# Two transformer blocks with latent, dilated and gated attention layers

A Trainium2 kernel in raw Bass, and a series of changes to it. Each change is traced through the code, then its result is given.

Weights stream through a ring of `raw` buffers, and each slot outside `WHOLE` is split by ScalarE into a high part in `whi` and by VectorE into a low part in `wlo`, three buffers of each. `gemm` walks the slots and issues three matmuls per tile on an operand pair such as `XH`, `XL` and the split weights into a pair of the PSUM banks `G`; slots in `WHOLE` multiply `FT` by the unsplit weights. Attention, transposes and norms are generators in `quick` and `slow`, which `pump` and `pump_ready` advance between slots. Ordering between engines is explicit: `Engine.mark` increments the engine's semaphore and returns a token, and `Engine.wait` waits for tokens, skipping any that is `None`.

## The inputs

The reference program's inputs, by name, type and shape:

~~~text
x: float32 [1, 256, 2048]
c: float32 [1, 2048]
positions: int32 [1, 256]
w_ada: float32 [1, 2048, 6144]
b_ada: float32 [1, 6144]
g_pre: float32 [1, 2048]
g_post: float32 [1, 2048]
w_in: float32 [1, 2048, 20032]
g_kv: float32 [1, 512]
w_kv_b: float32 [1, 512, 4096]
w_mla_proj: float32 [1, 2048, 2048]
w_dil_proj: float32 [1, 1024, 2048]
w_o: float32 [1, 2048, 2048]
p_2: float32 [2, 1, 256, 256]
positions_2: int32 [1, 256]
w_in_a_2: float32 [1, 2048, 6224]
w_out_a_2: float32 [1, 2048, 2048]
w_q_b_2: float32 [1, 2048, 4096]
w_kv_b_2: float32 [2048, 4096]
w_out_b_2: float32 [1, 2048, 2048]
ln_g_2: float32 [2, 2048]
ln_b_2: float32 [2, 2048]
w_ple_2: float32 [2, 256, 2048]
w_ple_gate_2: float32 [2, 2048, 2048]
~~~

## The kernel

This version passes the check below. Parts that the changes do not touch are left out, as marked.

~~~python
from contextlib import ExitStack
from collections import deque
import numpy as np
import concourse.bass as bass
from concourse import mybir
F32 = mybir.dt.float32
F32R = mybir.dt.float32r
I32 = mybir.dt.int32
ALU = mybir.AluOpType
ACT = mybir.ActivationFunctionType
AX = mybir.AxisListType.X
T = 256
D = 2048
KT = D // 128
NEG = -1e30
EPS = 1e-6
LN_EPS = 1e-5
ALPHA = 4 ** 0.25
INV_2PI = float(np.float32(1.0 / (2.0 * np.pi)))
MAGIC = 12582912.0
PI_A = 6.28125
PI_B = float(np.float32(np.round((2.0 * np.pi - PI_A) * 2.0 ** 22) / 2.0 ** 22))
PI_C = float(np.float32(2.0 * np.pi - PI_A - PI_B))
NRAW = 5
MORE = 6
NSPL = 3
AHEAD = NSPL - 1
SLACK = 0.2
BACKLOG = 2.0
STEPS = 3
R_MLA = (0, 32)
R_DIL = (32, 16)
R_A = (48, 64)
R_IDX = (112, 32)
NFREQ = 144
def inverse_frequencies():
    f = np.float32
    def first(r):
        e = np.arange(0, r, 2, dtype=f) / f(r)
        return (f(1.0) / np.power(f(500000.0), e)).astype(f)
    def second(half):
        e = -np.arange(half, dtype=f) / f(half)
        return np.power(f(10000.0), e).astype(f)
    return np.concatenate([first(64), first(32), second(64), second(32)])[None, :].astype(f)
def mask_table():
    q = np.arange(T)[:, None]
    k = np.arange(T)[None, :]
    rel = q - k
    causal = rel >= 0
    kinds = [causal, causal & (rel <= 128), causal & (rel % 4 == 0), causal & (rel % 16 == 0), rel > 0]
    m = np.stack([np.where(v, 0.0, NEG).astype(np.float32) for v in kinds], axis=0)
    return np.ascontiguousarray(np.concatenate([m[:, 0:128, 0:128], m[:, 128:, :]], axis=2).transpose(1, 0, 2))
Q0, KV0, ZM0, DQ0, ZD0, GM0, GD0 = 0, 3072, 3648, 5696, 14912, 15936, 17984
GATE0 = 10
STARTED = (2, 0, 3, 1, 4, 5, 6, 7, 8, 9, GATE0)
RESIDENT = (0, 1)
PARTIAL = (9, 2, 3, 4, 5, GATE0, 6, 7, 8)
WHOLE = frozenset([0, 1, *range(12, 22, 2), *range(24, 66, 4)])
GROUPS = ((0, 2), (2, 4), (4, 8), (8, 12))
SOURCES = {"w_in": ("w_in", 0), "w_ada": ("w_ada", 0), "w_kv_b": ("w_kv_b", 0), "w_mla": ("w_mla_proj", 0),
# ... lines 61 to 64 left out
def weight_plan():
    plan = []
    def plan_chunk(w, c0, n, nkt, k0=0):
        for k in range(k0, k0 + nkt, 2):
            plan.append(("w", w, c0, n, k))
    def plan_gemm(seq):
        for w, c0, n, nkt in seq:
            plan_chunk(w, c0, n, nkt)
    def dil_seq(u):
        seq = []
        for g in range(3):
            for part in range(3):
                seq.append(("w_in", DQ0 + 3072 * part + (g * 8 + 4 * u) * 128, 512, KT))
        seq.append(("w_in", ZD0 + 512 * u, 512, KT))
        return seq
    def mla_seq(m):
        return ([("w_in", ZM0 + 512 * m, 512, KT)] + [("w_in", Q0 + 384 * (2 * m + p), 384, KT) for p in range(2)]
                + [("w_kv_b", 512 * (2 * m + p), 512, 4) for p in range(2)])
    seq = dil_seq(0)
    opened = seq + mla_seq(0)[:1]
    def modulation(j):
        return [("ada", "w_ada", base + 128 * j, 512, k) for k in (0, 8) for base in (2048, 0)]
# ... lines 87 to 113 left out
    def ple_seq(layer):
        seq = []
        for c in range(4):
            seq += [(f"w_ple{layer}", 512 * c, 512, 2), (f"w_pg{layer}", 512 * c, 512, KT)]
        return seq
    def out_seq(w):
        for k0, n in ((0, 12), (12, 4)):
            for c in range(2):
                plan_chunk(w, 512 * c, 512, n, k0)
        plan_gemm([(w, 512 * c, 512, KT) for c in (2, 3)])
# ... lines 124 to 144 left out
    def __init__(self, eng, sem, base=0.0, per=0.0, lag=0.0):
        self.eng = eng
        self.sem = sem
        self.n = 0
        self.seen = {}
        self.base, self.per, self.lag = base, per, lag
        self.at = 0.0
    def busy(self, us):
        self.at += us
    def wait(self, *tokens):
        for t in tokens:
            if t is None:
                continue
            if isinstance(t, list):
                self.wait(*t)
                continue
            sem, value = t
            self.at = max(self.at, self.due.get((sem.name, value), 0.0))
            if self.seen.get(sem.name, 0) < value:
                self.seen[sem.name] = value
                self.eng.wait_ge(sem, value)
    def mark(self, ins):
        self.n += 1
        ins.then_inc(self.sem, 1)
        if self.per:
            free = 1
            for step, count in ins.ins.outs[0].ap[1:]:
                free *= count
            self.busy(self.base + self.per * free)
        self.due[(self.sem.name, self.n)] = self.at + self.lag
        return (self.sem, self.n)
def due_at(tokens):
    at = 0.0
    for t in tokens:
        if t is not None:
            at = max(at, due_at(t) if isinstance(t, list) else Engine.due.get((t[0].name, t[1]), 0.0))
    return at
AFTER_QUICK = "quick"
class Bank:
    def __init__(self, t):
        self.t = t
        self.free = []
def first_and_second_block(nc, i, out):
    ctx = ExitStack()
    with ctx:
        def sem(name):
            return ctx.enter_context(nc.semaphore(name))
        def sb(name, shape, dt=F32, stack=ctx):
            return stack.enter_context(nc.sbuf_tensor(name, shape, dt))
        Engine.due.clear()
        PE = Engine(nc.tensor, sem("s_pe"), lag=0.3)
        AC = Engine(nc.scalar, sem("s_act"), 0.18, 0.85e-3, 0.1)
        VE = Engine(nc.vector, sem("s_dve"), 0.14, 1.05e-3, 0.1)
        GP = Engine(nc.gpsimd, sem("s_pool"), 0.2, 3.4e-3, 0.1)
        SP = Engine(nc.sync, sem("s_sp"))
        dma_sems = {}
        def load(e, name, dst, src):
            s = sem("d_" + name)
            dma_sems[name] = s
            e.eng.dma_start(dst, src).then_inc(s, 16)
            return (s, 16)
        G = [Bank(ctx.enter_context(nc.psum_tensor(f"G{n}", [128, 512], F32))) for n in range(4)]
        A = [Bank(ctx.enter_context(nc.psum_tensor(f"A{n}", [128, 512], F32))) for n in range(4)]
# ... lines 208 to 211 left out
        XH = sb("XH", [128, KT, T], F32R)
        XL = sb("XL", [128, KT, T], F32R)
        FT = sb("FT", [128, KT, T])
        ident = sb("ident", [128, 128])
        ones = sb("ones", [128, 128])
        masks = sb("masks", [128, 4, 384])
        cosT = sb("cosT", [128, 2, NFREQ])
        sinT = sb("sinT", [128, 2, NFREQ])
        small = sb("small", [128, 64])
        nat = [sb(f"nat{n}", [128, 2, 512]) for n in range(2)]
        plan = weight_plan()
        place = [0]
        for kind, w, c0, cols, k in plan:
            place.append(place[-1] + 256 * cols)
        N = len(plan)
        n_open = next(n for n in range(N) if plan[n][4] == 12 and plan[n][0] == "w")
        home, before, uses = [], [], []
        held = {}
        for n in range(N):
            b = n % (NRAW + MORE) if n < n_open else n % NRAW
            home.append(b)
            before.append(held.get(b, (None, 0))[0])
            uses.append(held.get(b, (None, 0))[1] + 1)
            held[b] = (n, uses[n])
        def in_raw(n):
            return raw[home[n]]
        wslots = [n for n in range(N) if plan[n][0] == "w"]
        order = {n: k for k, n in enumerate(wslots)}
        loaded = [None] * N
        raw_free = [None] * N
        split_done = [None] * len(wslots)
        mm_done = [None] * len(wslots)
        state = {"dma": 0, "split": 0, "use": 0}
        def emit_loads():
            while state["dma"] < N:
                n = state["dma"]
                kind, w, c0, cols, k = plan[n]
                if before[n] is not None:
                    if raw_free[before[n]] is None:
                        return
                    SP.wait(raw_free[before[n]])
                done = (raw_sem[home[n]], 16 * uses[n])
                src = i["weights"][place[n]:place[n + 1]].rearrange("(p n) -> p n", p=128)
                nc.sync.dma_start(in_raw(n)[:, 0:2 * cols], src).then_inc(done[0], 16)
                loaded[n] = done
                SP.busy(cols / 340.0)
                Engine.due[(done[0].name, done[1])] = SP.at + 2.0
                state["dma"] += 1
        ada = {}
        def emit_modulation(n):
            kind, w, c0, cols, k = plan[n]
            f = c0 // 128
            r = in_raw(n)[:, :]
            VE.wait(loaded[n], ada["c"][k // 8], ada.get(("t", f)))
            t = VE.mark(nc.vector.tensor_tensor_reduce(
                r, r, ada["cs"][:, 128 * k:128 * k + 1024], 1.0,
                ada["b"][:, f:f + 1] if k == 0 else ada["half"][:, f:f + 1], ALU.mult, ALU.add,
                (ada["half"] if k == 0 else ada["mod"])[:, f:f + 1]))
            ada[("t", f)] = t
            raw_free[n] = [t]
        def emit_gate(n):
            kind, w, c0, cols, k = plan[n]
            VE.wait(loaded[n], ada.get("room"))
            a0 = c0 - 4096
            dst = ada["gate"][:, a0:a0 + 512]
            for kk in range(2):
                r = in_raw(n)[:, 512 * kk:512 * kk + 512]
                cc = csil[:, k + kk:k + kk + 1]
                if k + kk == 0:
                    t = VE.mark(nc.vector.tensor_scalar(dst, r, cc, None, ALU.mult))
                else:
                    VE.wait(ada[("t", c0)])
                    t = VE.mark(nc.vector.scalar_tensor_tensor(out=dst, in0=r, scalar=cc, in1=dst,
                                                               op0=ALU.mult, op1=ALU.add))
                ada[("t", c0)] = t
            raw_free[n] = [t]
            ada["gate_done"] = t
        def emit_splits(upto, most=10 ** 9):
            while state["split"] < min(N, most):
                n = state["split"]
                kind, w, c0, cols, k = plan[n]
                if loaded[n] is None:
                    return
                if kind == "ada":
                    emit_modulation(n)
                elif kind == "gate":
                    if "gate" not in ada:
                        return
                    emit_gate(n)
                else:
                    s = order[n]
                    if s > upto:
                        return
                    if s in WHOLE:
                        state["split"] += 1
                        continue
                    h, l = whi[s % NSPL], wlo[s % NSPL]
                    r = in_raw(n)
                    AC.wait(loaded[n], mm_done[s - NSPL] if s >= NSPL else None)
                    th = AC.mark(nc.scalar.activation(h[:, 0:2 * cols], r[:, 0:2 * cols], ACT.Copy))
                    VE.wait(th)
                    tl = VE.mark(nc.vector.tensor_tensor(l[:, 0:2 * cols], r[:, 0:2 * cols],
                                                         h[:, 0:2 * cols].bitcast(F32), ALU.subtract))
                    split_done[s] = tl
                    raw_free[n] = [tl]
                state["split"] += 1
                emit_loads()
        quick = deque()
        slow = deque()
        wants = {}
        def step(q):
            try:
                wants[id(q[0])] = next(q[0])
            except StopIteration:
                wants.pop(id(q[0]), None)
                q.popleft()
        def may_go(q):
            w = wants.get(id(q[0]))
            if w == AFTER_QUICK:
                return not quick
            return w is None or due_at(w) <= PE.at + SLACK
        def pump(n=1, only=None):
            for _ in range(n):
                q = only if only is not None else (quick or slow)
                if not q:
                    return
                step(q)
        def pump_ready():
            for _ in range(STEPS):
                if max(AC.at, VE.at) > PE.at + BACKLOG:
                    return
                for q in (quick, slow):
                    if q and may_go(q):
                        step(q)
                        break
                else:
                    return
        def drain(*queues):
            for q in queues:
                while q:
                    pump(1, q)
        def drain_all():
            while quick or slow:
                pump()
        gsel = [0]
        def next_pair():
            pair = [G[2 * gsel[0]], G[2 * gsel[0] + 1]]
            gsel[0] ^= 1
            return pair
        x_read = [None] * KT
        def gemm_slot(pair, cols, k0, nkt, xh, xl, ready, start=0, look=0):
            s = state["use"]
            n = wslots[s]
            assert plan[n][3] == cols and plan[n][4] == k0
            emit_splits(s + AHEAD)
            PE.wait(loaded[n] if s in WHOLE else split_done[s])
            for k in range(k0, min(k0 + 2 + look, nkt)):
                while ready[k] is None:
                    pump()
            for kk in range(2):
                k = k0 + kk
                PE.wait(whole_ready[k] if s in WHOLE else ready[k])
                for hf in range(2):
                    o = pair[hf].t[:, 0:cols]
                    if s in WHOLE:
                        ins = nc.tensor.matmul(o, FT[:, k, hf * 128:(hf + 1) * 128],
                                               in_raw(n)[:, kk * cols:(kk + 1) * cols],
                                               start=(k == start), stop=(k == nkt - 1))
                        continue
                    h = xh[:, k, hf * 128:(hf + 1) * 128]
                    l = xl[:, k, hf * 128:(hf + 1) * 128]
                    wh = whi[s % NSPL][:, kk * cols:(kk + 1) * cols]
                    wl = wlo[s % NSPL][:, kk * cols:(kk + 1) * cols]
                    nc.tensor.matmul(o, h, wh, start=(k == start), stop=False)
                    nc.tensor.matmul(o, h, wl, start=False, stop=False)
                    ins = nc.tensor.matmul(o, l, wh, start=False, stop=(k == nkt - 1))
            PE.busy(12 * (cols + 32) / 2400.0)
            t = PE.mark(ins)
            mm_done[s] = t
            if xh is XH:
                x_read[k0] = t
            if s in WHOLE:
                raw_free[n] = [t]
                emit_loads()
            state["use"] += 1
            pump_ready()
            return t
        def gemm(cols, nkt, xh, xl, ready, start=0, look=0, steps=None):
            pair = next_pair()
            PE.wait(pair[0].free, pair[1].free)
            for k0 in range(start, nkt, 2):
                if steps is not None:
                    next(steps, None)
                t = gemm_slot(pair, cols, k0, nkt, xh, xl, ready, start, look)
            return pair, t
        free = {}
        def act_copy(dst, src, waits, func=ACT.Copy, **kw):
            AC.wait(*waits)
            return AC.mark(nc.scalar.activation(dst, src, func, **kw))
        def to_nat(buf, pair, t, cols, key, func=ACT.Copy, acc=None, **kw):
            toks = []
            if acc is not None:
                for hf in range(2):
                    VE.wait(t, free.get(key))
                    toks.append(VE.mark(nc.vector.tensor_tensor(buf[:, hf, 0:cols], pair[hf].t[:, 0:cols],
                                                                acc[:, hf, :], ALU.add)))
                    pair[hf].free = [toks[-1]]
                return toks
            for hf in range(2):
                tk = act_copy(buf[:, hf, 0:cols], pair[hf].t[:, 0:cols], [t, free.get(key)], func, **kw)
                pair[hf].free = [tk]
                toks.append(tk)
            return toks
        rbuf = [None, None]
        def rope(dst, src, heads, dim, off, freqs, tok, hf):
# ... lines 427 to 432 left out
            s = sinT[:, hf, f0:f0 + r][:, None, :].to_broadcast([128, heads, r])
            GP.wait(tok, tables, free.get(("r", hf)))
            t1 = GP.mark(nc.gpsimd.tensor_tensor(ta, x, c, ALU.mult))
            VE.wait(tok, tables, free.get(("r", hf)))
            VE.mark(nc.vector.tensor_tensor(tb[:, :, 0, :], x[:, :, 1, :], s, ALU.mult))
            t2 = VE.mark(nc.vector.tensor_tensor(tb[:, :, 1, :], x[:, :, 0, :], s, ALU.mult))
# ... lines 439 to 444 left out
        def transposes(bank, srcs, waits):
            PE.wait(bank.free, *waits)
            for n, a in enumerate(srcs):
                ins = nc.tensor.transpose(bank.t[0:a.shape[1], 128 * n:128 * n + 128], a, ident[:, :])
            PE.busy(0.11 * len(srcs))
            return PE.mark(ins)
        def split_out(dh, dl, src, bank, t, waits):
            th = act_copy(dh, src, [t, *waits])
            VE.wait(th)
            tl = VE.mark(nc.vector.tensor_tensor(dl, src, dh.bitcast(F32), ALU.subtract))
            if bank is not None:
                bank.free = [tl]
            return tl
        def bank4(b, n):
            return b.t[:, 0:128 * n].rearrange("p (h n) -> p h n", h=n)
        pd = ExitStack()
        dil = sb("dil", [128, 9216], F32, pd)
        p0 = ExitStack()
        kept = sb("kept", [128, len(PARTIAL), 2, 512], F32, p0)
        raw += [sb(f"raw{NRAW + n}", [128, 1024], F32, p0) for n in range(MORE)]
        posi = sb("posi", [128, 4], I32, p0)
        posf = sb("posf", [128, 4], F32, p0)
        part = [kept[:, n] for n in range(len(PARTIAL))]
        sqx = dil[:, 0:4096].rearrange("p (k t) -> p k t", k=KT)
        cs = dil[:, 4096:6144]
        rst = dil[:, 6656:6912]
        ang = dil[:, 6912:7200].rearrange("p (h f) -> p h f", h=2)
# ... lines 472 to 475 left out
        mods = dil[:, 7712:7744]
        crow = kept[0:1, 0:2].rearrange("p a h n -> p (a h n)")
        csil = small[:, 0:16]
        ada.update(cs=cs, b=cols_[:, 0:32], half=halves, mod=mods)
        t_on = GP.mark(nc.gpsimd.memset(ones[:, :], 1.0))
        d_c = load(AC, "c", crow, i["c"][0:1, :])
        d_cols = load(AC, "cols", cols_, i["cols"][:, 0:48])
        d_x = [load(SP, f"xt{n}", FT[:, 4 * n:4 * n + 4, :], i["xT"][:, 4 * n:4 * n + 4, :]) for n in range(4)]
        emit_loads()
        def mask_of(kind, qb, nk):
            return masks[:, kind, 128 * qb:128 * qb + nk]
        PE.wait(d_c, t_on)
        t_cs = []
        t_sum = None
        for n in range(4):
            c_read = PE.mark(nc.tensor.matmul(A[n].t[:, :], ones[0:1, :], crow[:, 512 * n:512 * n + 512],
                                              start=True, stop=True))
            t_cs.append(act_copy(cs[:, 512 * n:512 * n + 512], A[n].t[:, :], [c_read], ACT.Silu))
            A[n].free = [t_cs[-1]]
            s4 = slice(4 * n, 4 * n + 4)
            t_sq = act_copy(sqx[:, s4, :], FT[:, s4, :], [d_x[n]], ACT.Square)
            if n:
                GP.wait(t_sq, t_sum)
                t_sum = GP.mark(nc.gpsimd.tensor_tensor(sqx[:, 0:4, :], sqx[:, 0:4, :], sqx[:, s4, :], ALU.add))
            else:
                t_sum = t_sq
        ada["c"] = [[t_cs[1], d_cols], [t_cs[3], d_cols]]
        t = t_sum
        PE.wait(t)
        for k in range(4):
            ins = nc.tensor.matmul(G[3].t[:, 0:T], ones[:, :], sqx[:, k, :], start=(k == 0), stop=(k == 3))
        t_ss = PE.mark(ins)
        emit_splits(-1, 4)
        VE.wait(t_ss)
        t = VE.mark(nc.vector.tensor_scalar(rst, G[3].t[:, 0:T], 1.0 / D, EPS, ALU.mult, ALU.add))
        G[3].free = [t]
        t = act_copy(rst, rst, [t], ACT.Sqrt)
        emit_splits(-1, 6)
        VE.wait(t)
        t_r = VE.mark(nc.vector.reciprocal(rst, rst))
        ready = [None] * KT
        whole_ready = [None] * KT
        first = [G[0:2], G[2:4]]
        part_tok = [[[c_read], [c_read]] for _ in PARTIAL]
        def operand_rows(lo, hi):
            tm = []
            scale = small[:, 40 + lo:40 + hi]
            VE.wait(d_cols, *[ada[("t", f)] for k in range(lo, hi) for f in (k, 16 + k)])
            t_sc = VE.mark(nc.vector.scalar_tensor_tensor(out=scale, in0=mods[:, 16 + lo:16 + hi], scalar=1.0,
                                                          in1=cols_[:, 32 + lo:32 + hi], op0=ALU.add, op1=ALU.mult))
            for k in range(lo, hi):
                h = FT[:, k, :]
# ... lines 528 to 530 left out
            for k in range(lo, hi):
                h = FT[:, k, :]
                whole_ready[k] = act_copy(h, h, [tm[k - lo]], ACT.Identity, bias=mods[:, k:k + 1])
            for k in range(lo, hi):
                h = FT[:, k, :]
# ... lines 536 to 571 left out
        def later_loads():
            d_csil = load(AC, "csil", csil, i["cols"][:, 48:64])
            d_id = load(AC, "id", ident[:, :], i["ident"])
            d_mask = load(AC, "mask", masks[:, :, :], i["masks"][:, 0:4, :])
            AC.wait(d_csil)
            return AC.mark(nc.scalar.activation(csil, csil, ACT.Silu)), d_id, d_mask
# ... lines 578 to 615 left out
        def rstd(dst, ssum, tmp, n, eps, waits):
            VE.wait(*waits)
            a = VE.mark(nc.vector.tensor_scalar(tmp, ssum, 1.0 / n, eps, ALU.mult, ALU.add))
            b = act_copy(tmp, tmp, [a], ACT.Sqrt)
            VE.wait(b)
            return VE.mark(nc.vector.reciprocal(dst, tmp))
        def head_rows(*args):
            for _ in head_steps(*args):
                pass
        def head_steps(dst, srcs, key, waits, done, banks):
            for n in range(0, len(srcs), 4):
# ... lines 627 to 634 left out
                else:
                    VE.wait(t, free.get(key))
                    tk = VE.mark(nc.vector.tensor_copy(dst(n, m), src))
                b.free = [tk]
# ... lines 639 to 641 left out
        def put_heads(on, t, tile0):
            for p, b in ((0, A[2]), (1, A[3])):
# ... lines 644 to 649 left out
                else:
                    VE.wait(tt_, free.get("F"))
                    tk = VE.mark(nc.vector.tensor_copy(dst, src))
                b.free = [tk]
# ... lines 654 to 656 left out
        def score_place(qb, h):
            if qb == 0:
                return A[0], h * 128, h * 128
            return (A[1], A[3])[h // 2], (h % 2) * 256, 512 + h * 256
# ... lines 661 to 699 left out
        def attention(scores, v, scale, mask, gate, tile0, waits, release, buf):
# ... lines 701 to 704 left out
            for n, (qb, h) in enumerate([(a, b) for a in range(2) for b in range(4)]):
                nk = 128 * (qb + 1)
                bk, o, so = score_place(qb, h)
                VE.wait(toks[0 if qb == 0 else 1 + h // 2], free.get("S"), d_mask, *waits)
                t = VE.mark(nc.vector.tensor_tensor_reduce(S[:, so:so + nk], bk.t[:, o:o + nk], mask(qb, nk),
                                                           1.0, -3e38, ALU.add, ALU.max, st[:, n:n + 1]))
# ... lines 711 to 729 left out
                for h in range(4):
                    n = 4 * qb + h
                    t = VE.mark(nc.vector.scalar_tensor_tensor(
                        out=on[:, qb, h * 128:(h + 1) * 128], in0=A[qb].t[:, h * 128:(h + 1) * 128],
                        scalar=st[:, 24 + n:25 + n], in1=gate(h, qb), op0=ALU.mult, op1=ALU.mult))
                A[qb].free = [t]
            release.append(t)
            yield [t, *A[2].free, *A[3].free]
            put_heads(on, t, tile0)
        p0.close()
        BH = sb("BH", [128, 8, T], F32R, pd)
        BL = sb("BL", [128, 8, T], F32R, pd)
        dqT = dil[:, 0:3072].rearrange("p (g h t) -> p g h t", g=3, h=4)
        dkT = dil[:, 3072:6144].rearrange("p (g h t) -> p g h t", g=3, h=4)
        dV = dil[:, 6144:9216].rearrange("p (g q n) -> p g q n", g=3, q=2)
        p1 = ExitStack()
        mqT = sb("mqT", [128, 6, T], F32, p1)
        mkT = sb("mkT", [128, 4, T], F32, p1)
        mV = sb("mV", [128, 2, 512], F32, p1)
        mG = [sb(f"mG{n}", [128, 2, 512], F32, p1) for n in range(2)]
        rbuf[0] = [sb(f"ra{n}", [128, 128], F32, p1) for n in range(2)]
        rbuf[1] = [sb(f"rb{n}", [128, 128], F32, p1) for n in range(2)]
        S_ = sb("S_", [128, 1536], F32, p1)
        PT_ = sb("PT_", [128, 1536], F32, p1)
        st_ = sb("st_", [128, 32], F32, p1)
        CH = sb("CH", [128, 4, T], F32R, p1)
        CL = sb("CL", [128, 4, T], F32R, p1)
# ... lines 757 to 762 left out
        def nat_done(n, tokens):
            nat_free[n] = tokens
            nat_busy[n] = False
        def next_nat():
            nsel[0] = (nsel[0] + 1) % 2
            while nat_busy[nsel[0]]:
                pump()
            nat_busy[nsel[0]] = True
            free["nat"] = nat_free[nsel[0]]
            return nat[nsel[0]], nsel[0]
        def nat_chunk(pair, t, cols, acc=None):
            b, n = next_nat()
            return b, n, to_nat(b, pair, t, cols, "nat", acc=acc)
        def heads4(b, hf):
            return b[:, hf, :].rearrange("p (h d) -> p h d", h=4)
# ... lines 778 to 790 left out
        def copy_rows(b, n, toks, dst, key):
            yield toks
            done = []
            d = dst[:, :, :].rearrange("p h t -> p (h t)")
            yield from head_steps(lambda m, c: d[:, m * 128:(m + c) * 128],
                      [b[:, hf, h * 128:(h + 1) * 128] for h in range(4) for hf in range(2)], key, toks, done, [A[2]])
            nat_done(n, (PE.sem, PE.n))
            ready_tok[key] = done
# ... lines 799 to 802 left out
        def dil_task(u, waits, release):
# ... lines 804 to 807 left out
            for h in range(4):
# ... lines 809 to 818 left out
                yield [ts]
                VE.wait(ts, free.get("S"), d_mask)
                for bk, so, w, g0, ng, m0 in ((A[0], 0, 128, 1, 3, 0), (A[1], 384, 256, 1, 2, 128),
                                              (A[3], 896, 256, 3, 1, 128)):
# ... lines 823 to 988 left out
            def scores(h, q, nk):
                p = h // 2
                return [(mqT[:, 3 * p + h % 2, q], mkT[:, h, 0:nk]), (mqT[:, 3 * p + 2, q], kz[:, h % 2, 0:nk])]
# ... lines 992 to 1031 left out
        GL = [dil[:, 4096 * n:4096 * n + 4096].rearrange("p (q n) -> p q n", q=2) for n in range(2)]
        gl_t = [[None] * 4, [None] * 4]
        gl_free = [list(rel)]
        def gate_chunk(g, c, steps=None):
            pair, t = gemm(512, KT, XH, XL, ready, steps=steps)
            gl_t[g][c] = []
            for hf in range(2):
                tk = act_copy(GL[g][:, hf, 512 * c:512 * c + 512], pair[hf].t[:, :], [t, *gl_free], ACT.Sigmoid)
                pair[hf].free = [tk]
                gl_t[g][c].append(tk)
            return t
# ... lines 1043 to 1049 left out
        GG = sb("GG", [128, D], F32, px)
# ... lines 1051 to 1060 left out
        def gate_task():
            t2 = None
            for c in range(4):
                PE.wait(A[3].free, ada["gate_done"], t_on)
                t = PE.mark(nc.tensor.matmul(A[3].t[:, :], ones[:, :], accg[:, 512 * c:512 * c + 512],
                                             start=True, stop=True))
# ... lines 1067 to 1074 left out
            rest["GG"] = t2
        def behind(steps, count):
            yield
            for _ in range(count):
                next(steps)
                yield
        def rows_to_x(r, lo=0, hi=KT):
            for k in range(lo, hi, 2):
                AC.wait(x_read[k], *ft_tok[k], *ft_tok[k + 1])
                th = AC.mark(nc.scalar.activation(XH[:, k:k + 2, :], FT[:, k:k + 2, :], ACT.Copy))
                VE.wait(th, x_read[k])
                tl = VE.mark(nc.vector.tensor_tensor(XL[:, k:k + 2, :], FT[:, k:k + 2, :],
                                                     XH[:, k:k + 2, :].bitcast(F32), ALU.subtract))
                r[k] = r[k + 1] = tl
                free["F"] = tl
                yield
# ... lines 1091 to 1097 left out
        for c in range(4):
            pair, t = gemm(512, KT, XH, XL, ready, steps=steps)
            for hf in range(2):
# ... lines 1101 to 1104 left out
                gl_t[0][c][hf] = tk
        x_used = t
        quick.append(gate_task())
        def x_from_nat(src, c, toks, r):
            for k in range(4 * c, 4 * c + 4, 2):
                b = A[(k // 2) % 4]
                yield [*toks, *b.free]
                t = transposes(b, [src[:, hf, (k + j) * 128:(k + j + 1) * 128] for j in range(2) for hf in range(2)],
                               toks)
                tk = split_out(XH[:, k:k + 2, :], XL[:, k:k + 2, :], b.t[:, :].rearrange("p (k n) -> p k n", k=2),
                               b, t, [x_used])
                r[k] = r[k + 1] = tk
        bready = [bt_tok[k] for k in range(8)]
        nready = [None] * KT
        for c in range(4):
            pair, t = gemm(512, 8, BH, BL, bready)
            toks = []
            for hf in range(2):
                d0 = GL[0][:, hf, 512 * c:512 * c + 512]
                d1 = GL[1][:, hf, 512 * c:512 * c + 512]
                VE.wait(t, *gl_t[1][c])
                tk = VE.mark(nc.vector.tensor_tensor(d1, pair[hf].t[:, :], d1, ALU.mult))
                pair[hf].free = [tk]
                VE.wait(tk, gl_t[0][c][hf])
                toks.append(VE.mark(nc.vector.tensor_tensor(d0, d0, d1, ALU.add)))
            quick.append(x_from_nat(GL[0], c, toks, nready))
        b_used = t
        ready = nready
        OUTn = GL[1]
        ss = small[:, 0:8]
        for c in range(4):
            pair, t = gemm(512, KT, XH, XL, ready)
            for hf in range(2):
                dst = OUTn[:, hf, 512 * c:512 * c + 512]
                ts = act_copy(sq[:, :], pair[hf].t[:, :], [t, free.get("sq")], ACT.Square,
                              accum_out=small[:, 4 * hf + c:4 * hf + c + 1])
                free["sq"] = ts
                VE.wait(ts, *gl_t[1][c], toks[1], rest["GG"])
                tk = VE.mark(nc.vector.tensor_tensor(dst, pair[hf].t[:, :], GG[:, 512 * c:512 * c + 512], ALU.mult))
                pair[hf].free = [tk]
        x_used = t
        VE.wait(ts)
        for hf in range(2):
            t = VE.mark(nc.vector.tensor_reduce(small[:, 8 + hf:9 + hf], small[:, 4 * hf:4 * hf + 4], AX, ALU.add))
        tr_ = rstd(small[:, 18:20], small[:, 8:10], small[:, 20:22], D, EPS, [t])
        drain_all()
        VE.wait(tr_, rest["GG"], d_x2)
        nready = [None] * KT
        def x1_part(c):
            s = slice(512 * c, 512 * c + 512)
            return [VE.mark(nc.vector.scalar_tensor_tensor(
                out=Xn[:, hf, s], in0=OUTn[:, hf, s], scalar=small[:, 18 + hf:19 + hf], in1=Xn[:, hf, s],
                op0=ALU.mult, op1=ALU.add)) for hf in range(2)]
        def new_x(part_of, r):
            toks = part_of(0)
            later = part_of(1)
            yield
            for c in range(4):
                if c in (1, 2):
                    later = part_of(c + 1)
                yield from x_from_nat(Xn, c, toks, r)
                toks = later
# ... lines 1167 to 1186 left out
        CP = sb("CP", [128, 3072], F32, p3)
        C2 = CP[:, 0:1536]
        PT2 = CP[:, 1536:3072]
        LB = CP[:, 0:D]
        PL = CP[:, D:3072].rearrange("p (q n) -> p q n", q=2)
# ... lines 1192 to 1195 left out
        LG = GG
# ... lines 1197 to 1208 left out
        def p_task():
            yield [d_pp]
            for layer in range(2):
                t = transposes(A[2], [p_sb[:, 2 * layer + hf, k * 128:(k + 1) * 128]
                                      for k in range(2) for hf in range(2)], [d_pp])
                tk = split_out(BH[:, 2 * layer:2 * layer + 2, :], BL[:, 2 * layer:2 * layer + 2, :],
                               A[2].t[:, :].rearrange("p (k n) -> p k n", k=2), A[2], t, [b_used])
                pready[layer] = [tk, tk]
            free["E"] = t
# ... lines 1218 to 1250 left out
        def topk_task():
            yield AFTER_QUICK
            rfree = [None, None]
            for qb in range(2):
# ... lines 1255 to 1257 left out
                for g in range(0, 16, per):
# ... lines 1259 to 1267 left out
                    R = S2[:, 512 * m:512 * m + 512]
# ... lines 1269 to 1301 left out
        def qi_chunk(c, pair, t):
            b, n, toks = nat_chunk(pair, t, (384, 384, 336)[c])
            quick.append(qi_task(c, b, n, toks))
            return b, n, toks
# ... lines 1306 to 1317 left out
        def att_a(c, tg, rel):
            yield AFTER_QUICK
            yield from attention(
                lambda h, q, nk: [(qTa[:, h, q], kTa[:, c, 0:nk])],
                lambda h, kb: Va[:, kb, c * 128:(c + 1) * 128], 128 ** -0.5,
                lambda qb, nk: pen[:, 128 * qb:128 * qb + nk], lambda h, qb: Gd[c % 2][:, qb, h * 128:(h + 1) * 128], 4 * c,
                [*ready_tok["qa"], *ready_tok["ka"], *ready_tok["va"], *tg, ready_tok["pen0"],
                 ready_tok["pen1"]], rel, buf2)
# ... lines 1326 to 1340 left out
        def rest_of_rows(steps):
            drain_all()
            yield from steps
        def layer_norm(layer, ready, steps):
# ... lines 1345 to 1385 left out
            def centred(c, hf):
                s = slice(512 * c, 512 * c + 512)
                d = Xn[:, hf, s]
                return VE.mark(nc.vector.scalar_tensor_tensor(out=d, in0=d, scalar=mv[:, hf, 0:1], in1=LG[:, s],
                                                              op0=ALU.subtract, op1=ALU.mult))
# ... lines 1391 to 1397 left out
            def norm_part(c):
                s = slice(512 * c, 512 * c + 512)
                toks = [None, None]
                for hf in (1, 0):
                    d = Xn[:, hf, s]
                    if c and hf:
                        t = act_copy(d, d, [t_st], ACT.Identity, bias=small[:, 58 + hf:59 + hf],
                                     scale=small[:, 56 + hf:57 + hf])
                        GP.wait(*ln_loaded)
                        for other, op in ((LG, ALU.mult), (LB, ALU.add)):
                            GP.wait(t)
                            t = GP.mark(nc.gpsimd.tensor_tensor(d, d, other[:, s], op))
                    else:
                        VE.wait(early[hf] if c == 0 else centred(c, hf))
                        t = VE.mark(nc.vector.scalar_tensor_tensor(
                            out=d, in0=d, scalar=small[:, 56 + hf:57 + hf], in1=LB[:, s], op0=ALU.mult, op1=ALU.add))
                    toks[hf] = t
                ln_tok[c] = toks
                if c == 3 and layer == 0:
                    GP.wait(*toks)
                    ln_loaded[:] = [load(GP, "lg1", LG[:, :], i["ln_g_2"][1:2, :].to_broadcast([128, D]))]
                return toks
            steps = new_x(norm_part, r)
            next(steps)
            quick.append(steps)
            return r
        ln_tok = [None] * 4
        def ple(layer, ready, last):
            nonlocal x_used
            outs = []
            for c in range(4):
                pair, t = gemm(512, 2, BH[:, 2 * layer:2 * layer + 2, :], BL[:, 2 * layer:2 * layer + 2, :],
                               pready[layer])
                b = PL
                free["pl"] = [free.get("PT"), free.get("pl_used")]
                toks = to_nat(b, pair, t, 512, "pl")
                trail = None
                if not last and c == 3:
                    drain_all()
                    r = [None] * KT
                    steps = rows_to_x(r)
                    trail = behind(steps, 4)
                pair, t = gemm(512, KT, XH, XL, ready, look=2 if c == 0 else 0, steps=trail)
                free["ga"] = [*grel[0], *grel[1], free.get("ga_used")]
                sg = to_nat(Ga, pair, t, 512, "ga", ACT.Sigmoid)
                tx = []
                for hf in range(2):
                    VE.wait(sg[hf], toks[hf], *ln_tok[c])
                    tk = VE.mark(nc.vector.tensor_tensor(Ga[:, hf, :], Ga[:, hf, :], b[:, hf, :], ALU.mult))
                    VE.wait(tk)
                    d = Xn[:, hf, 512 * c:512 * c + 512]
                    tx.append(VE.mark(nc.vector.tensor_tensor(d, d, Ga[:, hf, :], ALU.add)))
                free["pl_used"] = tk
                free["ga_used"] = tx[-1]
                if last:
                    SP.wait(*tx)
                    s = sem(f"d_out{c}")
                    nc.sync.dma_start(out[0].rearrange("(h p) n -> p h n", p=128)[:, :, 512 * c:512 * c + 512],
                                      Xn[:, :, 512 * c:512 * c + 512]).then_inc(s, 16)
                    outs.append((s, 16))
                elif c < 3:
                    quick.append(x_rows(c, tx))
            x_used = t
            free["PT"] = free["C"] = [free["pl_used"], *ln_tok[3]]
            if last:
                return outs
            def rest_of():
                for _ in range(2):
                    yield next(steps)
                yield from x_rows(3, tx)
                yield from steps
            return r, rest_of()
        def x_rows(c, tx):
            done = []
            yield tx
            d = FT[:, 4 * c:4 * c + 4, :].rearrange("p k t -> p (k t)")
            head_rows(lambda m, w: d[:, m * 128:(m + w) * 128],
                      [Xn[:, hf, (4 * c + k) * 128:(4 * c + k + 1) * 128] for k in range(4)
                       for hf in range(2)], "F", tx, done, [A[2], A[3]])
            for k in range(4 * c, 4 * c + 4):
                ft_tok[k] = done
        ready = layer_norm(0, rows, steps)
        ready, steps = ple(0, ready, False)
        def stick(c, tg, rel):
# ... lines 1482 to 1487 left out
            tz = []
            for m, (bk, so, nh, nk, m0) in enumerate(((A[0], 0, 4, 128, 0), (A[1], 512, 2, 256, 128),
                                                      (A[3], 1024, 2, 256, 128))):
                VE.wait(toks[m], free.get("S"), d_strict)
                t = VE.mark(nc.vector.scalar_tensor_tensor(
                    out=S2[:, so:so + 512].rearrange("p (h n) -> p h n", h=nh),
                    in0=bk.t[:, :].rearrange("p (h n) -> p h n", h=nh), scalar=sc,
                    in1=strict[:, m0:m0 + nk][:, None, :].to_broadcast([128, nh, nk]), op0=ALU.mult, op1=ALU.add))
                bk.free = [t]
                tz.append(t)
# ... lines 1498 to 1510 left out
            for m in range(3):
                sl = slice(512 * m, 512 * m + 512)
                VE.wait(t_l[m])
                t = VE.mark(nc.vector.scalar_tensor_tensor(out=E2[:, sl], in0=S2[:, sl], scalar=0.0, in1=E2[:, sl],
                                                           op0=ALU.max, op1=ALU.add))
                VE.wait(t, free.get("C"))
                w = 128 if m == 0 else 256
                for so in range(512 * m, 512 * m + 512, w):
# ... lines 1519 to 1567 left out
_INS = ["x", "c", "positions", "b_ada", "g_post", "g_kv", "p_2", "positions_2", "ln_g_2", "ln_b_2"]
def kernel(**inputs):
# ... lines 1570 to 1582 left out
    for name, a in given.items():
        arrays[f"in_{name}"] = a
        aps[name] = nc.dram_tensor(f"in_{name}", a.shape, mybir.dt.from_np(a.dtype), kind="ExternalInput").ap()
    out = nc.dram_tensor("out_0", (1, T, D), F32, kind="ExternalOutput").ap()
# ... lines 1587 to 1590 left out
~~~

## The check

Each version is built for the chip and then run in the instruction-level simulator with its race detector on. The run must end, and the outputs must be finite and agree with the reference within bounds. A version can fail by a data race (a PSUM bank conflict among them), a semaphore race, a deadlock, NaN or inf, wrong values, a read of memory that it has not written, or a refusal by the build. The simulator fills memory that was never written with NaN and refuses most reads of bytes that still belong to an earlier tile.

## Change 1, to the kernel above

~~~diff
--- before.py
+++ after.py
@@ -24,7 +24,7 @@
 NRAW = 5
 MORE = 6
 NSPL = 3
-AHEAD = NSPL - 1
+MORE_SPL = 1
 SLACK = 0.2
 BACKLOG = 2.0
 STEPS = 3
@@ -241,6 +241,15 @@
         raw_free = [None] * N
         split_done = [None] * len(wslots)
         mm_done = [None] * len(wslots)
+        s_late = next(s for s, n in enumerate(wslots) if plan[n][1] == "w_o") + 2
+        split_home, split_before = [], []
+        for s in range(len(wslots)):
+            ring = NSPL if s < s_late else NSPL + MORE_SPL
+            split_home.append(s % ring)
+            held = [p for p in range(s) if split_home[p] == split_home[s]] if s < s_late + 2 * ring else [s - ring]
+            split_before.append(held[-1] if held else None)
+        def ahead(s):
+            return NSPL - 1 if s < s_late - 2 else NSPL + MORE_SPL - 1
         state = {"dma": 0, "split": 0, "use": 0}
         def emit_loads():
             while state["dma"] < N:
@@ -286,6 +295,7 @@
                 ada[("t", c0)] = t
             raw_free[n] = [t]
             ada["gate_done"] = t
+        spare_free = []
         def emit_splits(upto, most=10 ** 9):
             while state["split"] < min(N, most):
                 n = state["split"]
@@ -305,9 +315,10 @@
                     if s in WHOLE:
                         state["split"] += 1
                         continue
-                    h, l = whi[s % NSPL], wlo[s % NSPL]
+                    h, l = whi[split_home[s]], wlo[split_home[s]]
                     r = in_raw(n)
-                    AC.wait(loaded[n], mm_done[s - NSPL] if s >= NSPL else None)
+                    AC.wait(loaded[n], spare_free if split_before[s] is None and s >= s_late else
+                            mm_done[split_before[s]] if split_before[s] is not None else None)
                     th = AC.mark(nc.scalar.activation(h[:, 0:2 * cols], r[:, 0:2 * cols], ACT.Copy))
                     VE.wait(th)
                     tl = VE.mark(nc.vector.tensor_tensor(l[:, 0:2 * cols], r[:, 0:2 * cols],
@@ -363,7 +374,7 @@
             s = state["use"]
             n = wslots[s]
             assert plan[n][3] == cols and plan[n][4] == k0
-            emit_splits(s + AHEAD)
+            emit_splits(s + ahead(s))
             PE.wait(loaded[n] if s in WHOLE else split_done[s])
             for k in range(k0, min(k0 + 2 + look, nkt)):
                 while ready[k] is None:
@@ -380,8 +391,8 @@
                         continue
                     h = xh[:, k, hf * 128:(hf + 1) * 128]
                     l = xl[:, k, hf * 128:(hf + 1) * 128]
-                    wh = whi[s % NSPL][:, kk * cols:(kk + 1) * cols]
-                    wl = wlo[s % NSPL][:, kk * cols:(kk + 1) * cols]
+                    wh = whi[split_home[s]][:, kk * cols:(kk + 1) * cols]
+                    wl = wlo[split_home[s]][:, kk * cols:(kk + 1) * cols]
                     nc.tensor.matmul(o, h, wh, start=(k == start), stop=False)
                     nc.tensor.matmul(o, h, wl, start=False, stop=False)
                     ins = nc.tensor.matmul(o, l, wh, start=False, stop=(k == nkt - 1))
@@ -739,6 +750,9 @@
         p0.close()
         BH = sb("BH", [128, 8, T], F32R, pd)
         BL = sb("BL", [128, 8, T], F32R, pd)
+        for n in range(MORE_SPL):
+            for ring, spare in ((whi, BH), (wlo, BL)):
+                ring.append(spare[:, 4 + 4 * n:8 + 4 * n, :].rearrange("p k t -> p (k t)"))
         dqT = dil[:, 0:3072].rearrange("p (g h t) -> p g h t", g=3, h=4)
         dkT = dil[:, 3072:6144].rearrange("p (g h t) -> p g h t", g=3, h=4)
         dV = dil[:, 6144:9216].rearrange("p (g q n) -> p g q n", g=3, q=2)
@@ -1129,6 +1143,7 @@
                 toks.append(VE.mark(nc.vector.tensor_tensor(d0, d0, d1, ALU.add)))
             quick.append(x_from_nat(GL[0], c, toks, nready))
         b_used = t
+        spare_free.append(t)
         ready = nready
         OUTn = GL[1]
         ss = small[:, 0:8]
~~~

The change adds a fourth split buffer to `whi` and `wlo`, carved from `BH` and `BL`, and switches slots from `s_late` onward to the larger ring with a longer look-ahead. Two things are to be checked: whether `mm_done[split_before[s]]` is set whenever `emit_splits` waits on it around `s_late`, and whether every other access to tiles 4 to 7 of `BH` and `BL` is ordered before `spare_free`.

Write L for `s_late`. `ahead` returns 2 below slot L - 2 and 3 from there, so the call at slot L - 2 splits slots L and L + 1 while `mm_done` is filled only through L - 3. The column bounds `Q0` to `GD0` give 8 chunks of 384 columns, two for the 576 columns at `KV0` and 32 of 512, so 42 chunks of `w_in` at 8 slots; `w_kv_b` adds 8 × 2, the `gl_t[0]` product 4 × 8, the `BH` product 4 × 4: 400 slots. The first `w_o` slot is 400 and L is 402. Since 401 % 3 = 2 and 402 % 4 = 2, `split_before[402]` is 401.

At slot 400, `mm_done[401]` is `None`, and `Engine.wait` skips it. ScalarE's copy of slot 402 into `whi[2]` waits only for its load. No wait orders it after the copy of slot 401 into `whi[2]`, and slot 401's matmuls, still to be issued, would read slot 402's weights.

`gemm(512, 8, BH, BL, bready)` reads tiles 4 to 7, matmuls complete in program order, and `spare_free` holds the last token; `p_task` writes tiles 0 to 3. The race is on `whi[2]`.

Verdict: it fails with a data race.

Result: the version failed with a data race.

~~~text
RaceCondition: Single-core race (core 0)
WRITE(whi2) without proper synchronization with prior op WRITE(whi2) which is Activation instruction #676, but this WRITE is only synchronized with Activation instructions through #671.
Prior Instruction I-10676 : ACT Activation wait:S[s_pe]>=549 out=[dt.float32r@whi2_set:[[1024, 128], [1, 1024]]] in=[dt.float32@raw2_set:[[1024, 128], [1, 1024]], 0, 1, 0] func=ActivationFunctionType.Copy  update:S[s_act]++1
Current Instruction I-10702 : ACT Activation wait:S[raw_sem3]>=1376 out=[dt.float32r@whi2_set:[[1024, 128], [1, 1024]]] in=[dt.float32@raw3_set:[[1024, 128], [1, 1024]], 0, 1, 0] func=ActivationFunctionType.Copy  update:S[s_act]++1
~~~

## Change 2, to the kernel above

~~~diff
--- before.py
+++ after.py
@@ -486,21 +486,22 @@
             return masks[:, kind, 128 * qb:128 * qb + nk]
         PE.wait(d_c, t_on)
         t_cs = []
-        t_sum = None
         for n in range(4):
-            c_read = PE.mark(nc.tensor.matmul(A[n].t[:, :], ones[0:1, :], crow[:, 512 * n:512 * n + 512],
-                                              start=True, stop=True))
-            t_cs.append(act_copy(cs[:, 512 * n:512 * n + 512], A[n].t[:, :], [c_read], ACT.Silu))
+            t = PE.mark(nc.tensor.matmul(A[n].t[:, :], ones[0:1, :], crow[:, 512 * n:512 * n + 512],
+                                         start=True, stop=True))
+            t_cs.append(act_copy(cs[:, 512 * n:512 * n + 512], A[n].t[:, :], [t], ACT.Silu))
             A[n].free = [t_cs[-1]]
+        c_read = t
+        ada["c"] = [[t_cs[1], d_cols], [t_cs[3], d_cols]]
+        t = None
+        for n in range(4):
             s4 = slice(4 * n, 4 * n + 4)
             t_sq = act_copy(sqx[:, s4, :], FT[:, s4, :], [d_x[n]], ACT.Square)
             if n:
-                GP.wait(t_sq, t_sum)
-                t_sum = GP.mark(nc.gpsimd.tensor_tensor(sqx[:, 0:4, :], sqx[:, 0:4, :], sqx[:, s4, :], ALU.add))
+                VE.wait(t_sq, t)
+                t = VE.mark(nc.vector.tensor_tensor(sqx[:, 0:4, :], sqx[:, 0:4, :], sqx[:, s4, :], ALU.add))
             else:
-                t_sum = t_sq
-        ada["c"] = [[t_cs[1], d_cols], [t_cs[3], d_cols]]
-        t = t_sum
+                t = t_sq
         PE.wait(t)
         for k in range(4):
             ins = nc.tensor.matmul(G[3].t[:, 0:T], ones[:, :], sqx[:, k, :], start=(k == 0), stop=(k == 3))
~~~

The change issues the four `Silu` chunks of `cs` before the squares of `FT`, and sums the squares in `sqx` on the vector engine instead of GPSIMD. Two things are to be checked: whether the `t` that `PE.wait` receives covers every square and addition into `sqx`, and whether `c_read` and `ada["c"]` still cover every read of `crow` and write of `cs` that later code relies on.

For n = 0, `t` is the token of the first square. For n = 1, 2 and 3, `VE.wait(t_sq, t)` waits for square n and for the previous sum, and the addition into `sqx[:, 0:4, :]` becomes the new `t`. The last `t` is therefore the third addition, which stands behind four squares and two earlier additions. `PE.wait(t)` precedes the four matmuls on `sqx[:, k, :]`, k = 0 to 3, so all they read is complete.

`c_read = t` stands directly after the first loop, so it is the token of the fourth matmul on `crow`. The Trainium skill's page "TensorE: Matmul & The Clock Gate" says matmuls complete in program order, so it covers all four reads, and `part_tok` starts from it. `emit_modulation` reads `cs` columns 0 to 1023 for k = 0 and 1024 to 2047 for k = 8. `t_cs[1]` and `t_cs[3]` are the tokens of chunks 1 and 3, and ScalarE's queue is strict FIFO, so each covers the chunk before it. `ada["c"]` is set before `emit_splits(-1, 4)`. Both places hold.

Verdict: it passes the check.

Result: the version passed the check.

## Change 3, to the kernel above

~~~diff
--- before.py
+++ after.py
@@ -1431,14 +1431,15 @@
                 b = PL
                 free["pl"] = [free.get("PT"), free.get("pl_used")]
                 toks = to_nat(b, pair, t, 512, "pl")
-                trail = None
+                pair, t = gemm(512, KT, XH, XL, ready, look=2 if c == 0 else 0)
+                free["ga"] = [*grel[0], *grel[1], free.get("ga_used")]
                 if not last and c == 3:
                     drain_all()
+                    x_used = t
                     r = [None] * KT
                     steps = rows_to_x(r)
-                    trail = behind(steps, 4)
-                pair, t = gemm(512, KT, XH, XL, ready, look=2 if c == 0 else 0, steps=trail)
-                free["ga"] = [*grel[0], *grel[1], free.get("ga_used")]
+                    next(steps)
+                    next(steps)
                 sg = to_nat(Ga, pair, t, 512, "ga", ACT.Sigmoid)
                 tx = []
                 for hf in range(2):
@@ -1462,7 +1463,7 @@
             if last:
                 return outs
             def rest_of():
-                for _ in range(2):
+                for _ in range(4):
                     yield next(steps)
                 yield from x_rows(3, tx)
                 yield from steps
~~~

The change runs the last gate `gemm` of the first `ple` without interleaved `rows_to_x` steps, issuing two steps after it and four in `rest_of`. Two things are to be checked: whether the six steps before `x_rows(3, tx)` touch only rows whose `ft_tok` is current, and whether `free["ga"]`, now built before `drain_all`, holds every release that the write of `Ga` needs.

`rows_to_x` yields after each pair of rows, so two steps in `ple` and four in `rest_of` cover k = 0, 2, 4, 6, 8 and 10, rows 0 to 11. `x_rows(c, tx)` fills `FT` rows 4c to 4c + 3 and then sets `ft_tok`; chunks 0 to 2 are queued in `quick`, and `drain_all()` empties it before the first step. Rows 12 to 15 are read only after `x_rows(3, tx)`. Each step also waits for `x_read[k]`, which the finished `gemm` call has set to its own slot's token for all eight pairs, so `XH` and `XL` are overwritten after their last readers.

For c = 0 to 2 the emitted calls are those of the kernel, so `Ga` is first overwritten at c = 0 behind the same `grel` entries. At c = 3 the earlier users of `Ga` are chunk 2's two sigmoids, products and additions. `free["ga_used"]` is `tx[-1]`, the addition ending that chain, and it is in `free["ga"]` before `drain_all()` runs. `to_nat` passes it to `AC.wait`, so the list is complete where it is built.

Verdict: it passes the check.

Result: the version passed the check.

## Change 4, on top of change 2

~~~diff
--- before.py
+++ after.py
@@ -370,7 +370,7 @@
                     pump()
             for kk in range(2):
                 k = k0 + kk
-                PE.wait(whole_ready[k] if s in WHOLE else ready[k])
+                PE.wait(ready[k])
                 for hf in range(2):
                     o = pair[hf].t[:, 0:cols]
                     if s in WHOLE:
@@ -388,8 +388,6 @@
             PE.busy(12 * (cols + 32) / 2400.0)
             t = PE.mark(ins)
             mm_done[s] = t
-            if xh is XH:
-                x_read[k0] = t
             if s in WHOLE:
                 raw_free[n] = [t]
                 emit_loads()
@@ -1432,14 +1430,15 @@
                 b = PL
                 free["pl"] = [free.get("PT"), free.get("pl_used")]
                 toks = to_nat(b, pair, t, 512, "pl")
-                trail = None
+                pair, t = gemm(512, KT, XH, XL, ready, look=2 if c == 0 else 0)
+                free["ga"] = [*grel[0], *grel[1], free.get("ga_used")]
                 if not last and c == 3:
                     drain_all()
+                    x_used = t
                     r = [None] * KT
                     steps = rows_to_x(r)
-                    trail = behind(steps, 4)
-                pair, t = gemm(512, KT, XH, XL, ready, look=2 if c == 0 else 0, steps=trail)
-                free["ga"] = [*grel[0], *grel[1], free.get("ga_used")]
+                    next(steps)
+                    next(steps)
                 sg = to_nat(Ga, pair, t, 512, "ga", ACT.Sigmoid)
                 tx = []
                 for hf in range(2):
@@ -1463,7 +1462,7 @@
             if last:
                 return outs
             def rest_of():
-                for _ in range(2):
+                for _ in range(4):
                     yield next(steps)
                 yield from x_rows(3, tx)
                 yield from steps
~~~

The change makes whole-weight slots wait on `ready`, drops the `x_read` assignment in `gemm_slot`, and moves the `rows_to_x` steps in `ple` after the last gate `gemm`. Two things are to be checked: whether `ready[k]` implies that the `FT` rows read by whole-weight matmuls are final, and whether `rows_to_x` overwrites `XH` and `XL` only after the last matmuls reading them finish.

`gemm_slot` already runs `while ready[k] is None:` for every slot, whole ones included, so `PE.wait(ready[k])` always receives a token. In `operand_rows` the in-place `act_copy(h, h, [tm[k - lo]], ACT.Identity, bias=mods[:, k:k + 1])` comes before the next loop over the same rows. This place does not decide.

The removed `x_read[k0] = t` was what filled `x_read` in `gemm_slot`; its entries keep the `None` of `x_read = [None] * KT`. In `rows_to_x`, `AC.wait(x_read[k], *ft_tok[k], *ft_tok[k + 1])` skips `None` and keeps only the tokens of the copies that filled `FT`. Those follow transposes on PE and order nothing issued there afterwards. The added `x_used = t` is not read by `rows_to_x`.

`gemm` calls `next(steps, None)` before each slot, and `ple` calls `next(steps)` straight after its last gate product. Between the slots of a `gemm`, ScalarE can then overwrite `XH[:, k:k + 2, :]` while `matmul(o, h, wl, ...)` on those rows is in flight. `XL` has the same gap, but VectorE first waits for `th`, so the write of `XH` races first.

Verdict: it fails with a data race.

Result: the version failed with a data race.

~~~text
RaceCondition: Single-core race (core 0)
WRITE(XH) without proper synchronization with prior op READ(XH) which is PE instruction #4580, but this WRITE is only synchronized with PE instructions through #4578.
Prior Instruction I-9340 :  PE Matmult out=[dt.float32@G2_set:[[512, 128], [1, 512]]] in=[dt.float32r@wlo2_set:[[1024, 128], [1, 512]], dt.float32r@XH_set:[[4096, 128], [1, 128]]] start_tensor_calc=False stop_tensor_calc=False tile_size=(128, 128) tile_position=(0, 0) 
Current Instruction I-9352 : ACT Activation wait:S[s_act]>=252 out=[dt.float32r@XH_set:[[4096, 128], [1, 512]]] in=[dt.float32@FT_set:[[4096, 128], [1, 512]], 0, 1, 0] func=ActivationFunctionType.Copy  update:S[s_act]++1
~~~
